# A change to a kernel

A Trainium2 kernel in raw Bass. Each change is traced through the code before it is run; then its result is given, and at the end why.

## The inputs

From the reference program:

~~~python
D_MODEL = 1024
BATCH = 1
SEQ = 256
DEPTH = 2
F32 = jnp.float32
EPS = 1e-6
MEM_LEN = 256
MAX_POS_OFFSET = 1024
SSM_WIDTH = 512
SSM_GROUP = 16
SSM_GROUPS = SSM_WIDTH // SSM_GROUP
SSM_STATE = 64
DT_MIN = 1e-3
DT_MAX = 1e-1
ATT_HEAD_DIM = 64
ATT_SLOTS = 4
DIL_PAIRS = ((128, 1), (512, 4), (2048, 16))
N_DIL = len(DIL_PAIRS)
ATT_HEADS = ATT_SLOTS * N_DIL
ATT_WIDTH = ATT_HEADS * ATT_HEAD_DIM
ATT_OUT = ATT_SLOTS * ATT_HEAD_DIM
BLOCK = 128
ROPE_THETA = 10000.0
X_HEADS = 4
X_HEAD_DIM = 128
X_WIDTH = X_HEADS * X_HEAD_DIM
N_BRANCH = 3
IN_COLS = SSM_WIDTH + 3 * ATT_WIDTH + X_WIDTH + N_BRANCH * D_MODEL
D_FF = 2816
N_EXPERTS = 8
TOP_K = 2
D_FF_EXPERT = 3584
N_DENSE = (DEPTH + 1) // 2
N_MOE = DEPTH // 2
kernel_name = 'hybrid_s5_dilated_memory_moe_block'
~~~

The reference program's inputs, by name, type and shape:

~~~text
x: float32 [1, 256, 1024]
mem: float32 [1, 256, 1024]
positions: int32 [1, 256]
norm_mix: float32 [2, 1024]
w_in: float32 [2, 1024, 6400]
ssm_a_re: float32 [2, 32, 64]
ssm_a_im: float32 [2, 32, 64]
ssm_log_dt: float32 [2, 32]
ssm_b_re: float32 [2, 32, 64, 16]
ssm_b_im: float32 [2, 32, 64, 16]
ssm_c_re: float32 [2, 32, 16, 64]
ssm_c_im: float32 [2, 32, 16, 64]
ssm_d: float32 [2, 512]
ssm_w_glu: float32 [2, 512, 1024]
w_ssm_out: float32 [2, 512, 1024]
att_q_norm: float32 [2, 64]
att_k_norm: float32 [2, 64]
w_att_out: float32 [2, 256, 1024]
norm_mem: float32 [2, 1024]
w_mem_kv: float32 [2, 1024, 1024]
mem_q_norm: float32 [2, 128]
mem_k_norm: float32 [2, 128]
w_mem_out: float32 [2, 512, 1024]
w_o: float32 [2, 1024, 1024]
norm_ffn: float32 [2, 1024]
ffn_w_gate: float32 [1, 1024, 2816]
ffn_w_up: float32 [1, 1024, 2816]
ffn_w_down: float32 [1, 2816, 1024]
moe_w_router: float32 [1, 1024, 8]
moe_w_gate: float32 [1, 8, 1024, 3584]
moe_w_up: float32 [1, 8, 1024, 3584]
moe_w_down: float32 [1, 8, 3584, 1024]
~~~

## The kernel

This version passes the check below. Parts that the changes do not touch are left out, as marked.

~~~python
import math
from contextlib import ExitStack
import numpy as np
import concourse.bass as bass
from concourse import mybir
F32 = mybir.dt.float32
F32R = mybir.dt.float32r
I32 = mybir.dt.int32
ALU = mybir.AluOpType
ACT = mybir.ActivationFunctionType
AX = mybir.AxisListType
P = 128
BANK = 512
# ... lines 14 to 21 left out
def decoder_trunk(nc, x_in, mem_in, positions, norm_mix, w_in, a_re, a_im, log_dt, b_re, b_im,
# ... lines 23 to 25 left out
    _, SEQ, D = x_in.shape
# ... lines 27 to 29 left out
    KD = D // P
# ... lines 31 to 53 left out
    TILE = 2048
    KT = TILE // BANK
    R = 3
    RM = 7
    H = 3
    KV_TILES, IN_FULL = 4, COLS // BANK
    MIX_TILES = KV_TILES + 2 * IN_FULL + 1 + 2 + 2 + 1 + 2 + 4
    NF = FF // 256
    FFN_TILES = 3 * NF
    NFE = FE // BANK
    MOE_TILES = 6 * NFE
    CAP, GROUP = 3 * 32, 32
    FIXED = 1
    SHORT = (FIXED, NE - 1)
    SORTED = NE - FIXED
    HALVES, BLOCK = 2 * NE, FE // 8
    WIDE = 4 * BLOCK
    RH, RD = KD + 2, 7
    DOWN_TILES = FE // 2 // (2 * P)
    HIDDEN = 2 * KD * HALVES - RD
    PLACE = [m % RH for m in range(HIDDEN)]
    ARRIVALS = [PLACE[:m + 1].count(PLACE[m]) for m in range(HIDDEN)]
    PRIOR = [max((i for i in range(m) if PLACE[i] == PLACE[m]), default=None) for m in range(HIDDEN)]
    def ring_index(n):
        return n if n < KD else n - RD
    def ring_tile(m):
        return m if m < KD else m + RD
    LANDED_USED = ring_tile(max(m for m in range(HIDDEN) if PLACE[m] < 3)) + 1
    assert BLOCK <= BANK and 2 * DOWN_TILES * 2 * P == FE and WIDE == 2 * DOWN_TILES * P
    assert COLS == IN_FULL * BANK + 256 and FF % 256 == 0 and FE % BANK == 0 and NF % 2 == 1
    assert FFN_TILES % H == 0 and MOE_TILES % RM == 0
    ctx = ExitStack()
    sems = {}
    def sem(name):
        if name not in sems:
            sems[name] = ctx.enter_context(nc.semaphore(name))
        return sems[name]
    def buffers(stack):
        return lambda name, shape, dt=F32: stack.enter_context(nc.sbuf_tensor(name, shape, dt))
    with ctx:
        sb = buffers(ctx)
        ps = ctx.enter_context(nc.psum_tensor("ps", [P, 8, BANK], F32))
        def renamed(name, shape, dt):
            with ExitStack() as place:
                return place.enter_context(nc.sbuf_tensor(name, shape, dt))
        sb("edge", [P, 224])
        x = sb("x", [P, C, D])
        end_halves = renamed("end_halves", [P, 2, BANK], F32R)
        end_hi, end_lo = end_halves[:, 0], end_halves[:, 1]
        h_hi = renamed("h_hi", [P, C, D], F32R)
        in_hi = renamed("in_hi", [P, KD, SEQ], F32R)
        h = sb("h", [P, C, D])
        xT_lo = renamed("xT_lo", [P, KD, SEQ], F32R)
        with ExitStack() as idle_hidden:
            buffers(idle_hidden)("hT_place", [P, WIDE])
            gates = buffers(idle_hidden)("gates", [P, 3, BLOCK])
            spare_place = buffers(idle_hidden)("spare_place", [P, WIDE])
        hT = sb("hT", [P, KD, SEQ])
        xT_hi = sb("xT_hi", [P, KD, SEQ], F32R)
        ring_lo = renamed("ring_lo", [P, R, TILE], F32R)
        with ExitStack() as idle_ring:
            aT_last = buffers(idle_ring)("aT_last", [P, 2, BANK], F32R)
            h_lo = buffers(idle_ring)("h_lo", [P, C, D], F32R)
            xe = buffers(idle_ring)("xe", [P, KD, 3 * P])
# ... lines 118 to 121 left out
        before = sb("before", [P, P])
# ... lines 123 to 137 left out
        with ExitStack() as idle_memory:
            memory_place = buffers(idle_memory)("memory_place", [P, WIDE])
        aT_end = renamed("aT_end", [P, 2 * DOWN_TILES, CAP], F32)
        memT = sb("memT", [P, KD, MEM])
        aT = renamed("aT", [P, 2 * DOWN_TILES, CAP], F32)
# ... lines 143 to 145 left out
        mix = ExitStack()
        mb = buffers(mix)
# ... lines 148 to 150 left out
        soT_hi = renamed("soT_hi", [P, KS, SEQ], F32R)
        mem_lo = renamed("mem_lo", [P, KD, MEM], F32R)
        uT = mb("uT", [P, KS, SEQ])
        soT_lo = renamed("soT_lo", [P, KS, SEQ], F32R)
        gT = mb("gT", [P, KS, SEQ])
        last_ring = ExitStack()
        ring_e = buffers(last_ring)("ring_e", [P, RM - 1, TILE])
        last_ring.close()
        ring_h = renamed("ring_h", [P, KD - 1, WIDE], F32)
        gT_hi = renamed("gT_hi", [P, KS, SEQ], F32R)
        bT = mb("bT", [P, NJ // 4, 2, P])
        gT_lo = renamed("gT_lo", [P, KS, SEQ], F32R)
# ... lines 163 to 174 left out
        early = ExitStack()
        eb = buffers(early)
# ... lines 177 to 184 left out
        ahead = ExitStack()
        ab = buffers(ahead)
# ... lines 187 to 195 left out
        first = ExitStack()
        sb1 = buffers(first)
# ... lines 198 to 200 left out
        late = ExitStack()
        lb = buffers(late)
        qkT = lb("qkT", [P, 2, HEADS // 2, SEQ])
        turned = renamed("turned", [P, 2, C, AW], F32)
# ... lines 205 to 211 left out
        ffn = ExitStack()
        fb = buffers(ffn)
        ring_d = renamed("ring_d", [P, RD, TILE], F32)
# ... lines 215 to 218 left out
        gate_act = fb("gate_act", [P, BANK])
        act_out = fb("act_out", [P, BANK])
        dense_only = ExitStack()
        hT_hi = buffers(dense_only)("hT_hi", [P, KD, SEQ], F32R)
        hT_lo = buffers(dense_only)("hT_lo", [P, KD, SEQ], F32R)
        dense_only.close()
        before_r = fb("before_r", [P, P], F32R)
        ones_r = fb("ones_r", [P, P], F32R)
        slot_ramp = fb("slot_ramp", [P, P])
        before_row = fb("before_row", [P, NE])
        limit = fb("limit", [P, NE])
        row_of = fb("row_of", [P, C, NE])
        own_row = fb("own_row", [P, C, NE])
        pick = fb("pick", [P, 2, C])
        row_i = fb("row_i", [P, 2, C], I32)
        weight = fb("weight", [P, 2, C])
        last_dispT = fb("last_dispT", [P, 2, C * P], F32R)
        acts = renamed("acts", [P, 3, BLOCK], F32)
        xe_hi = fb("xe_hi", [P, KD, P], F32R)
        xe_lo = fb("xe_lo", [P, KD, P], F32R)
        y_rows = renamed("y_rows", [P, D], F32)
        y_hi = fb("y_hi", [P, D], F32R)
        y_part = renamed("y_part", [P, D], F32)
        y_lo = fb("y_lo", [P, D], F32R)
        disp_plain = renamed("disp_plain", [P, C, 2, P], F32)
        disp = fb("disp", [P, C, 2, P], F32R)
        dispT = fb("dispT", [P, C * P], F32R)
        lg = fb("lg", [P, C, NE])
        cmp_ = fb("cmp", [P, 2, C, NE, NE])
        tie = fb("tie", [P, NE, NE])
        sel = fb("sel", [P, C, NE], F32R)
        rank = fb("rank", [P, C, NE])
        gate = fb("gate", [P, C, NE])
        slot_of = fb("slot_of", [P, C, NE + 1])
        rstat = fb("rstat", [P, 8])
        most = fb("most", [P, 1], I32)
        counts = fb("counts", [P, NE])
        place = fb("place", [P, SORTED])
        rank_at = fb("rank_at", [P, SORTED])
# ... lines 258 to 263 left out
        ffn.close()
        TURNS = MOE_TILES // RM
        def groups(e):
            return 2 if e in SHORT else 3
        def slots(e):
            return GROUP * groups(e)
        def first_row(e):
            return 1 + sum(slots(i) for i in range(e))
        slot_rows = nc.dram_tensor("slot_rows", [first_row(NE - 1), D], F32).ap()
        landed = ring_h[:].rearrange("p r n -> p (r n)")[:, 0:2 * C * D].rearrange("p (i c d) -> p i c d", c=C, d=D)
        def by_rows(t):
            return t.rearrange("(c p) d -> p c d", p=P)
        def gathers_before(pair):
            return pair
        def combines_before(e):
            return e - (NE - 1)
        def hidden_place(n):
            if KD <= n < KD + RD:
                r = (n - KD + 2) % RD
                return ring_d[:, r, 0:WIDE], (full_d[r], 16 * EARLIER[r])
            m = ring_index(n)
            return hidden_tile(PLACE[m]), (full_h[PLACE[m]], 16 * ARRIVALS[m])
        def hidden_tile(k):
            if k >= KD:
                return (spare_place[:], memory_place[:])[k - KD]
            return ring_h[:, k, :] if k < KD - 1 else hT[:].rearrange("p k t -> p (k t)")[:, 0:WIDE]
        def down_rounds(e):
# ... lines 291 to 296 stand in the diff
                       ((1, 0, 0), (1, 1, 2), (1, 1, 0), (1, 1, 1)))
        def taken_blocks(part):
            return range(part * KT, (part + 1) * KT)
        def last_rows_of(half):
            return slice(2 * GROUP * half, 2 * GROUP * (half + 1))
        def own_columns(e):
            return e % 3 * P
        def pair_at(h):
            return (h // 4 + 1, h % 2) if h % 4 in (2, 3) and h < HALVES - 4 else None
        def activations(h):
            return aT if h < HALVES - 1 else aT_end
        def by_quarters(t):
            return t.rearrange("p (b i j) -> p i b j", i=4, j=2 * GROUP)
# ... lines 310 to 357 left out
        def mix_tiles(l):
# ... lines 359 to 367 left out
            t += [blocks(w_att_out[l], 0, 2, 0, D)]
# ... lines 369 to 434 left out
        full_h = [sem(f"expert_tile_arrived_{r}") for r in range(RH)]
        FIRST_PASS = [PLACE.count(r) for r in range(RH)]
        full_d = [*full, *up_full, sem("last_place_arrived")]
        MIXED = BASE[1] + MIX_TILES
        PAIRS = [MIX_TILES + i for i in range(4)] + [MIX_TILES + 3 * f - 1 + i for f in range(2, NF) for i in range(2)]
        EARLIER = [len(range(r, MIXED, R)) for r in range(R)] + [sum(n % R == r for n in PAIRS) for r in range(R)] + [0]
        EARLIER = [count + 1 for count in EARLIER]
# ... lines 442 to 449 left out
        def load_matrices(queue, l):
            s = lparams
            for r, w in enumerate((b_re, b_im)):
                queue.dma_start(b_raws[l][:, r], w[l].rearrange("(j g) p c -> (g p) j c", g=2)).then_inc(s, 16)
            for r, w in enumerate((c_re, c_im)):
# ... lines 455 to 458 left out
        def _(sp):
            def load(n, src, shift=0, blocks_=None, cols_=slice(None)):
                if n >= R:
                    i = n - R if n < BASE[1] + R else n - R - BASE[1]
                    if MIX_TILES <= i and n < BASE[1] + R:
                        sp.wait_ge(sem("lo_ready"), i - MIX_TILES + 1 + R * shift)
                    else:
                        name, count = USES[i]
                        sp.wait_ge(sem(name), count + (0 if n < BASE[1] + R else {"columns_done": COL_TILES}.get(name, MIDDLE)))
                v = ring[:, n % R, :].rearrange("p (k n) -> p k n", k=blocks_ or src.shape[1])
                sp.dma_start(v[:, :, cols_], src).then_inc(full[n % R], 16)
                return v
            sp.dma_start(h[:], mem_in[0].rearrange("(c p) d -> p c d", p=P)).then_inc(sem("mem_loaded"), 16)
            for i, g in enumerate((norm_mix, norm_mem, norm_ffn)):
                sp.dma_start(par_rows[i * L * KD:(i + 1) * L * KD, :], g.rearrange("l (k p) -> (l k) p", p=P)).then_inc(
                    sem("par_loaded"), 16)
            o = 3 * L * KD
            for g, n in ((ssm_d, L * KS), (g_mq, L), (g_mk, L)):
                sp.dma_start(par_rows[o:o + n, :], g.rearrange("l (k p) -> (l k) p", p=P)).then_inc(sem("par_loaded"), 16)
# ... lines 478 to 481 left out
            sp.dma_start(x[:], x_in[0].rearrange("(c p) d -> p c d", p=P)).then_inc(sem("x_loaded"), 16)
            load(2, mix_tiles(0)[2])
            sp.dma_start(pos_i[:], positions.rearrange("o (c p) -> p (o c)", p=P)).then_inc(sem("pos_loaded"), 16)
            for l in range(L):
                for i, src in enumerate(mix_tiles(l)):
                    if l > 0 or i >= R:
                        load(BASE[l] + i, src)
                if l == 0:
                    n0 = MIX_TILES
                    def load_pair(n, f, half, shift=0):
# ... lines 492 to 495 left out
                        sp.dma_start(v[:, :, 256:BANK], up).then_inc(up_full[n % R], 16)
# ... lines 497 to 503 left out
                    with sp.Fori(2, NF) as f:
# ... lines 505 to 508 left out
            sp.dma_start(rt[:], router[0].rearrange("(k p) e -> p k e", p=P)).then_inc(sem("router_loaded"), 16)
            sp.wait_ge(sem("slot_used"), L * (UNITS + 2))
            sp.wait_ge(sem("probsT_ready"), L * UNITS)
            experts_at = list(range(FIXED))
            def load_order():
                sp.wait_ge(sem("routed"), 1)
                for i in range(SORTED):
                    experts_at.append(sp.value_load(order_i[0:1, i:i + 1], min_val=0, max_val=NE - 1))
            def load_hidden(n):
                in_ring = not KD <= n < KD + RD
                if in_ring and PRIOR[ring_index(n)] is not None:
                    sp.wait_ge(sem("hidden_tiles_used"), ring_tile(PRIOR[ring_index(n)]) + 1)
                elif n == KD - 1:
                    sp.wait_ge(sem("logits_done"), 1)
                elif n == KD:
                    sp.wait_ge(sem("merged_ready"), 2 * L)
                    sp.wait_ge(sem("mixer_hi_ready"), 2 * L * MIX_TILES)
                elif n == KD + RD - 2:
                    sp.wait_ge(sem("columns_done"), COL_TILES * L)
                t, k = n // (2 * KD), n % KD
                w, cols = (moe_gate, moe_up)[n // KD % 2], slice(t % 2 * WIDE, (t % 2 + 1) * WIDE)
                if t // 2 < FIXED:
                    src = w[0][t // 2, k * P:(k + 1) * P, cols]
                else:
                    src = w[0].rearrange("e k n -> (e k) n")[bass.ds(experts_at[t // 2] * D + k * P, P), cols]
                place, arrived = hidden_place(n)
                sp.dma_start(place, src).then_inc(arrived[0], 16)
            def load_down(n):
                if n >= RD:
                    sp.wait_ge(sem("down_tiles_used"), n - RD + 1)
                else:
                    sp.wait_ge(sem("hidden_tiles_used"), KD + (n - 2) % RD + 1)
                e, i = n // (2 * DOWN_TILES), n % (2 * DOWN_TILES)
                if e < FIXED:
                    src = moe_down[0][e, i * 2 * P:(i + 1) * 2 * P, :]
# ... lines 544 to 549 stand in the diff
                    load_down(DOWN_TILES * h + i)
            FIRST_LOADS = (*range(KD - 1), *range(KD, KD + RD - 2), KD - 1, *range(KD + RD - 2, 2 * KD))
            for t in range(HALVES):
                if t == 2 * FIXED:
                    load_order()
                for n in FIRST_LOADS if t == 0 else range(2 * KD * t, 2 * KD * t + KD):
                    load_hidden(n)
                if t >= 1:
                    load_downs(t - 1, 0)
                    for n in range(2 * KD * t + KD, 2 * KD * (t + 1)):
                        load_hidden(n)
                    load_downs(t - 1, 1)
            for part in range(2):
                load_downs(HALVES - 1, part)
            def load_e(p, e, src):
                sp.wait_ge(sem("lo_ready"), FFN_TILES + MOE_TILES * e + p - RM + 1)
                v = expert_tile(p).rearrange("p (k n) -> p k n", n=src.shape[2])
                sp.dma_start(v, src).then_inc(full_h[p % RM], 16)
            def moe_src(e, f, i):
                w = (moe_gate, moe_gate, moe_up, moe_up)[i]
                src = w[0].rearrange("e k n -> (e k) n")[
                    bass.ds(e * D + (i % 2) * KT * P, KT * P), bass.ds(f * BANK, BANK)]
                return src.rearrange("(k p) n -> p k n", p=P)
            def moe_down_src(e, f, i):
                src = moe_down[0].rearrange("e k n -> (e k) n")[
                    bass.ds(e * FE + f * BANK + i * 2 * P, 2 * P), :]
                return src.rearrange("(k p) n -> p k n", p=P)
            def expert_loads(e, turn):
                for i in range(4):
                    load_e(i, turn, moe_src(e, 0, i))
                for f in range(1, NFE):
                    for i in range(4):
                        load_e(6 * f - 2 + i, turn, moe_src(e, f, i))
                    for i in range(2):
                        load_e(6 * f + 2 + i, turn, moe_down_src(e, f - 1, i))
                for i in range(2):
                    load_e(MOE_TILES - 2 + i, turn, moe_down_src(e, NFE - 1, i))
            rows_out = out[0].rearrange("(c p) d -> p c d", p=P)
            for half in range(2):
                o = slice(half * BANK, (half + 1) * BANK)
                sp.wait_ge(sem("added"), 3 + 2 * half)
                sp.dma_start(rows_out[:, :, o], x[:, :, o]).then_inc(sem("stored"), 16)
# ... lines 592 to 598 stand in the diff
                sp.wait_ge(sem("added"), 1 + 4 * combines_before(3 * NE))
                sp.dma_start(rows_out, x[:]).then_inc(sem("stored"), 16)
                sp.wait_ge(sem("stored"), 16 * 3)
            sp.wait_ge(sem("stored"), 16 * 2)
        @block.gpsimd
        def _(pool):
            built = sem("pool_chain")
            n = [0]
            def chain(ins):
                n[0] += 1
                ins.then_inc(built, 1)
                pool.wait_ge(built, n[0])
            def ssm_zeros(l):
# ... lines 612 to 621 left out
            def second_input(l):
# ... lines 623 to 638 left out
                for r, (p, q, op) in enumerate(((g_re, g_im, ALU.subtract), (g_im, g_re, ALU.add))):
# ... lines 640 to 691 left out
            for l in range(L):
                for qk, g in enumerate((g_q, g_k)):
                    pool.dma_start(gqk[:, l, qk, :], g[l:l + 1, :].to_broadcast([P, HD])).then_inc(params, 16)
            def rsqrt_mean(dst, src, count, of, done, eps=EPS):
                pool.wait_ge(*of)
                chain(nc.gpsimd.tensor_scalar(src, src, 1.0 / count, eps, ALU.mult, ALU.add))
                nc.gpsimd.tensor_tensor(dst, src, half_neg[:, 0:src.shape[1]], ALU.pow).then_inc(done, 1)
            rsqrt_mean(rs[:, 0:C], ss[:, 0:C], D, (sem("mem_squared"), 1), sem("mem_rs"))
            for l in range(L):
                if l == 0:
                    second_input(0)
                rsqrt_mean(rs[:, 2:2 + C], ss[:, 2:2 + C], D, (sem("x_squared"), 2 * l + 1), sem("x_rs"))
# ... lines 704 to 728 left out
                    nc.gpsimd.tensor_tensor(w[:, :, 1, :], wc[:, :, 1, :], wp[:, :, 0, :], ALU.add).then_inc(
                        sem("states_ready"), 1)
                rsqrt_mean(flat(scale_mq), rm[:, 0].rearrange("p c h -> p (c h)"), 1, (sem("mq_squared"), l + 1),
                           sem("mq_rs"), XD * EPS)
                if l == L - 1:
                    pool.wait_ge(sem("x_squared"), 2 * L)
                    chain(nc.gpsimd.tensor_tensor(ss[:, 2:2 + C], ss[:, 2:2 + C], ss[:, 0:C], ALU.add))
                rsqrt_mean(rs[:, 2:2 + C], ss[:, 2:2 + C], D, (sem("x_squared"), 2 * l + 2), sem("x_rs"))
                if l == 0:
                    load_matrices(nc.gpsimd, 1)
                    ssm_zeros(1)
                    second_input(1)
                    second_output(1)
                    rotary_gains(1)
            def expert_rows():
                pool.wait_ge(sem("h_ready"), C + 1)
                chain(nc.gpsimd.memset(y_part[0:1, :], 0.0))
                pool.dma_start(slot_rows[0:1, :], y_part[0:1, :]).then_inc(sem("rows_stored"), 16)
                for e in range(NE - 1):
                    pool.wait_ge(sem("y_taken"), e + 1)
                    pool.dma_start(slot_rows[first_row(e):first_row(e + 1), :], y_rows[0:slots(e)]).then_inc(
                        sem("rows_stored"), 16)
                pool.wait_ge(sem("token_rows_known"), 1)
                pool.wait_ge(sem("rows_stored"), 16 * NE)
                pool.wait_ge(sem("hidden_tiles_used"), LANDED_USED)
                for i in range(2):
                    for c in range(C):
                        pool.indirect_dma_start(landed[:, i, c], None, slot_rows,
                                                bass.IndirectOffsetOnAxis(row_i[:, i, c:c + 1], 0)).then_inc(
                            sem("rows_landed"), 16)
            expert_rows()
        @block.tensor
        def _(pe):
            tr = [0]
# ... lines 763 to 825 left out
            def block_pairs(src, k0, k1, wait):
                for k in range(k0, k1, 2):
                    batch([src[:, c, (k + i) * P:(k + i + 1) * P] for i in range(2) for c in range(C)], wait)
# ... lines 829 to 831 left out
            def mixer(l):
# ... lines 833 to 891 left out
                def rotated_input(v):
# ... lines 893 to 898 left out
                    for r in range(2):
                        col = SEQ + r * HALF
                        for late in range(2):
                            for s, j in enumerate(visit_groups(v)):
# ... lines 903 to 918 left out
                def state_output(v):
# ... lines 920 to 923 left out
                    for m, by in enumerate((cT, cT2)):
                        for r in range(2):
                            for s, j in enumerate(visit_groups(v)):
# ... lines 927 to 946 left out
                def head_blocks(src, o, count, wait):
                    for i in range(0, count, 2):
                        batch([src[:, c, o + (i + d) * P:o + (i + d + 1) * P] for d in range(2) for c in range(C)], wait)
# ... lines 950 to 1073 left out
                w_hi, w_lo = split_weights(n + 2, D)
# ... lines 1075 to 1102 left out
            def dense():
# ... lines 1104 to 1120 left out
                def down(f, m, shift, first, end, between=None, lhs=(aT_hi, aT_lo)):
                    pe.wait_ge(sem("actT_ready"), f)
                    w_hi, w_lo = split_tile(m, D, shift)
# ... lines 1124 to 1173 left out
            def experts():
# ... lines 1175 to 1201 left out
                def gather(pair, half, bank=6, dispatches=3):
                    pe.wait_ge(sem("dispatch_ready"), pair + dispatches)
                    pe.wait_ge(sem("h_ready"), C + 1)
                    for k in range(half * KT, (half + 1) * KT):
                        o = ps[:, bank + k % KT // 2, k % 2 * 2 * P:(k % 2 + 1) * 2 * P]
                        for i, part_ in enumerate((h_hi, h_lo)):
# ... lines 1208 to 1230 left out
                def down(a, m, shift, first, end, between=None, lhs=(aT_hi, aT_lo), halves=False):
                    pe.wait_ge(sem("actT_ready"), a)
                    for i in range(2):
                        w_hi, w_lo = split_tile(m + i, D, shift)
# ... lines 1235 to 1251 left out
                def gather_rows(e):
                    pe.wait_ge(sem("dispatch_ready"), e // 2 + 2)
                    pe.wait_ge(sem("products_ready"), 1)
                    for half in range(2):
                        o = slice(half * BANK, (half + 1) * BANK)
                        for i, part_ in enumerate((h_hi, h_lo)):
# ... lines 1258 to 1261 left out
                def row_transposes(e, part):
                    for i, k in enumerate(taken_blocks(part)):
                        last = nc.tensor.transpose(ps[:, 6 + part, i * CAP:i * CAP + slots(e)],
# ... lines 1265 to 1272 left out
                def columns_product(h, banks):
                    e, own = h // 2, own_columns(h // 2)
                    for k in range(KD):
# ... lines 1276 to 1283 left out
                        place, arrived = hidden_place(n)
                        pe.wait_ge(*arrived)
                        w = by_quarters(place)
                        for g in range(groups(e)):
                            for i in range(4):
                                last = nc.tensor.matmul(ps[GROUP * i:GROUP * (i + 1), banks + g, 0:BLOCK].rearrange(
# ... lines 1290 to 1293 left out
                        last.then_inc(sem("hidden_tiles_used"), 1)
# ... lines 1295 to 1297 left out
                    elif h > 1:
                        pe.wait_ge(sem("products_ready"), h)
                    columns_product(h, 0)
                def up_columns(h):
                    if h > 0:
                        pe.wait_ge(sem("gates_ready"), h + 1)
                    columns_product(h, 4 if h == 0 else 0)
                def down_columns(h, part):
                    e = h // 2
                    pe.wait_ge(sem("aT_ready"), h + 1)
                    if h % 2 == 0 and part == 0 and e > 0:
                        pe.wait_ge(sem("y_taken"), e)
                    for i in ((0, 1, 2), (3, 4, 5, 6))[part]:
                        n = down_tiles[0]
                        down_tiles[0] += 1
# ... lines 1313 to 1326 stand in the diff
                    pe.wait_ge(sem("dispatch_ready"), NE // 2 + 2)
                    for half in range(2):
                        for c in range(C):
                            col = (half * C + c) * P
                            last = nc.tensor.transpose(ps[:, 2, col:col + P], disp_plain[:, c, half, :], ident[:])
                    last.then_inc(sem("dispatchT_done"), 1)
                def last_combine():
                    pe.wait_ge(sem("dispatchT_ready"), 1)
                    for c, half in ADD_BY_HALVES:
                        if (c, half) == (0, 0):
                            pe.wait_ge(sem("y_half_ready"), 1)
                        elif (c, half) == (0, 1):
                            pe.wait_ge(sem("y_ready"), 1)
# ... lines 1340 to 1344 left out
                def first_pass():
                    first_gather()
                    for h in range(HALVES):
# ... lines 1348 to 1366 left out
                    down_columns(HALVES - 1, 0)
                    down_columns(HALVES - 1, 1)
                    last_combine()
                def expert(pair, odd, last_one):
                    e = 2 * pair + odd - NE
                    ci = combines_before(2 * pair + odd)
# ... lines 1373 to 1378 left out
                    for c in range(C):
                        last = nc.tensor.transpose(ps[:, 3, c * P:(c + 1) * P], disp_plain[:, c, odd, :], ident[:])
# ... lines 1381 to 1391 left out
                    ahead_ = odd and not last_one
# ... lines 1393 to 1412 left out
                def first_gather():
                    pe.wait_ge(sem("dispatch_ready"), 1)
                    pe.wait_ge(sem("h_hi_ready"), C)
                    for half in range(2):
                        o = slice(half * BANK, (half + 1) * BANK)
                        for i, part_ in enumerate((h_hi, h_lo)):
# ... lines 1419 to 1439 left out
                with pe.If(busiest > CAP):
# ... lines 1441 to 1448 left out
        def _(act):
            emptied = [0]
            cols = [0]
            def from_batch(moves):
                act.wait_ge(sem("transposed"), emptied[0] + 1)
                for dst, src, scale in moves(ps[:, 4 + emptied[0] % 4, :]):
                    last = nc.scalar.activation(dst, src, ACT.Copy, scale=scale)
# ... lines 1456 to 1491 left out
            def sum_squares(slot, src, done, junk=h):
                for c in range(C):
                    last = nc.scalar.activation(junk[:, c, 0:D], src[:, c, :], ACT.Square,
# ... lines 1495 to 1511 left out
            def tables(l, pieces=range(2)):
                for piece in pieces:
                    j0, j1 = TABLE_PIECES[piece]
                    act.wait_ge(sem("phase_ready"), 2 * l + piece + 1)
# ... lines 1516 to 1518 left out
            def mixer(l):
# ... lines 1520 to 1625 left out
                def head_squares(src, o, dim, heads, sums, scrap, rows=range(C)):
                    for c in rows:
                        for hd in range(heads):
                            last = nc.scalar.activation(scrap(c, hd), src[:, c, o + hd * dim:o + (hd + 1) * dim],
# ... lines 1630 to 1765 left out
                def branch_gate(b, done):
                    o = slice(GATE0 + b * D, GATE0 + (b + 1) * D)
# ... lines 1768 to 1794 left out
            def hi_part(src, src_full, m, shift, after=True, up=None):
# ... lines 1796 to 1800 left out
                nc.scalar.activation(hi[:, m % H, :], src, ACT.Copy).then_inc(sem("hi_ready"), 1)
            def dense():
# ... lines 1803 to 1850 left out
                def from_next_batch(moves):
                    next_batches[0] += 1
                    act.wait_ge(sem("next_batch_done"), next_batches[0])
                    for dst, src, scale in moves(ps[:, 3, :]):
                        last = nc.scalar.activation(dst, src, ACT.Copy, scale=scale)
# ... lines 1856 to 1879 left out
            def experts():
                def split(p, e):
                    hi_part(expert_tile(p), (full_h[p % RM], 16 * (FIRST_PASS[p % RM] + TURNS * e + p // RM + 1)), FFN_TILES + p,
# ... lines 1883 to 1907 left out
                def gathered_high(pair, odd, half):
                    k = slice(half * KT, (half + 1) * KT)
                    act.wait_ge(sem("xe_scaled"), 2 * gathers_before(pair) + 1 + half)
                    nc.scalar.activation(xe_hi[:, k], xe[:, k, odd * P:(odd + 1) * P], ACT.Copy).then_inc(
                        sem("xe_hi_ready"), 1)
                def gate_silu(h):
                    act.wait_ge(sem("hidden_tiles_used"), 2 * KD * h + KD)
                    if h > 0:
                        act.wait_ge(sem("products_ready"), h)
                    n = groups(h // 2)
                    nc.scalar.activation(gates[:, 0:n], ps[:, 0:n, 0:BLOCK], ACT.Silu).then_inc(sem("gates_ready"), 1)
                def take_rows(e, part):
                    act.wait_ge(sem("rows_transposed"), 2 * (e - FIXED) + part + 1)
                    own = own_columns(e)
                    for i, k in enumerate(taken_blocks(part)):
                        last = nc.scalar.activation(xe[:, k, own:own + slots(e)],
                                                    ps[:, 6 + part, i * CAP:i * CAP + slots(e)], ACT.Copy,
                                                    scale=gains[:, 2, 1, k:k + 1])
                    last.then_inc(sem("xe_taken"), 1)
                def last_rows():
# ... lines 1928 to 1935 stand in the diff
                    act.wait_ge(sem("rows_gathered"), 2)
                    nc.scalar.activation(xe[0:slots(0), KT:KD, 2 * P:3 * P],
                                         ps[0:slots(0), 7, :].rearrange("p (k j) -> p k j", j=P), ACT.Copy).then_inc(
                        sem("xe_taken"), 1)
                    for h in range(HALVES):
                        gate_silu(h)
                        if h == 1:
                            for part in range(2):
                                take_rows(FIXED, part)
                    last_rows()
                def expert(pair, odd, last_one):
                    e = 2 * pair + odd - NE
                    ci = combines_before(2 * pair + odd)
# ... lines 1949 to 1972 left out
                    if not last_one:
                        act.wait_ge(sem("split_used"), M + s0 + MOE_TILES - 4)
                        for half in range(2):
                            gathered_high(pair + odd, 1 - odd, half)
# ... lines 1977 to 1979 left out
                    rest = slice(0, D)
                    if last_one:
                        rest = slice(BANK, D)
# ... lines 1983 to 2002 left out
                with act.If(busiest > CAP):
# ... lines 2004 to 2010 left out
        def _(dve):
# ... lines 2012 to 2014 left out
            def chain(ins):
                n[0] += 1
                ins.then_inc(done, 1)
                dve.wait_ge(done, n[0])
# ... lines 2019 to 2027 left out
            def weights_low(l, count=1):
                for _ in range(count):
# ... lines 2030 to 2032 left out
                    for half, o in enumerate(TILE_HALVES):
# ... lines 2034 to 2062 left out
            def scale_rows(dst, src, r0):
                for c in range(C):
                    last = V.tensor_scalar(dst[:, c, :], src[:, c, :], rs[:, r0 + c:r0 + c + 1], None, ALU.mult)
# ... lines 2066 to 2079 left out
            def constants():
                dve.wait_ge(sem("consts_ready"), 1)
                V.tensor_copy(ramp[:], ramp_i[:])
                for c in range(C):
                    for i, g in enumerate((1, 2)):
# ... lines 2085 to 2127 left out
            def state_matrices(l):
# ... lines 2129 to 2136 left out
                for r, (p, q, op) in enumerate(((f_re, f_im, ALU.subtract), (f_im, f_re, ALU.add))):
# ... lines 2138 to 2145 left out
            def even(t):
                return t.rearrange("p (k m) -> p m k", m=2)[:, 0, :]
            def table_turns():
                for j in range(NJ):
                    last = V.tensor_scalar(costab[:, j, :], even(ramp[:]), spT[:, 2, j:j + 1], ROUND, ALU.mult, ALU.add)
                chain(last)
                chain(V.tensor_scalar(flat(costab), flat(costab), ROUND, None, ALU.subtract))
            def table_coarse(l, between=None):
                dve.wait_ge(sem("b2_bar_ready"), l + 1)
                for j in range(NJ):
                    if j == NJ // 2 and between is not None:
                        between()
                    last = V.scalar_tensor_tensor(out=sintab[:, j, :], in0=even(ramp[:]), scalar=spT[:, 3, j:j + 1],
# ... lines 2159 to 2162 left out
            def table_fine(between=None):
                for j in range(NJ):
                    if j == NJ // 2 and between is not None:
                        between()
                    last = V.scalar_tensor_tensor(out=sintab[:, j, :], in0=even(ramp[:]), scalar=spT[:, 0, j:j + 1],
# ... lines 2168 to 2198 left out
            def ssm(l):
                if l > 0:
                    weights_low(l)
                for v in range(NV):
# ... lines 2203 to 2221 left out
                    for s, j in enumerate(visit_groups(v)):
# ... lines 2223 to 2245 left out
            def attention_inputs(l):
# ... lines 2247 to 2251 left out
                def rotate(i, rows=range(C)):
# ... lines 2253 to 2255 left out
                    for c in rows:
                        if l == 0 and i == 0:
                            dve.wait_ge(sem("queries_normed"), c + 1)
                        for r, t in enumerate((a, b)):
# ... lines 2260 to 2284 left out
                if l == 0:
                    for c, done_ in enumerate(("first_keys_ready", "qk_ready")):
# ... lines 2287 to 2355 left out
            def gate_of(b, half):
                return z[:, :, GATE0 + b * D + half * BANK:GATE0 + b * D + (half + 1) * BANK]
# ... lines 2358 to 2381 left out
            def last_residual():
                pair = 2 * (cols[0] % 2)
                dve.wait_ge(sem("first_rows_mixed"), 1)
                V.tensor_tensor(x[:, 0, BANK:D], ps[:, pair, :], x[:, 0, BANK:D], ALU.add)
                dve.wait_ge(sem("columns_done"), cols[0] + 1)
                for q in range(2):
                    o = slice(q * BANK // 2, (q + 1) * BANK // 2)
                    xo = x[:, 1, BANK:D][:, o]
# ... lines 2390 to 2417 left out
            def lo_part(src, m, shift):
                dve.wait_ge(sem("hi_ready"), m + 1 + shift)
                last = V.tensor_tensor(lo[:, m % H, :], src, hi[:, m % H, :].bitcast(F32), ALU.subtract)
# ... lines 2421 to 2530 left out
            def expert_order():
# ... lines 2532 to 2556 left out
                V.memset(spill[:], float(CAP))
# ... lines 2558 to 2561 left out
                chain(V.tensor_scalar(spill[:, others], spill[:, others], float(CAP), None, ALU.add))
# ... lines 2563 to 2609 left out
            def experts():
# ... lines 2611 to 2622 left out
                def gathered_low(e, odd, half):
                    k = slice(half * KT, (half + 1) * KT)
                    dve.wait_ge(sem("xe_hi_ready"), 2 * e + 1 + half)
                    V.tensor_tensor(xe_lo[:, k], xe[:, k, odd * P:(odd + 1) * P], xe_hi[:, k].bitcast(F32),
# ... lines 2627 to 2629 left out
                def add_rows(e_here, e, order=ADD_BY_ROWS, by=gate):
                    ci = combines_before(e)
                    dve.wait_ge(sem("added"), 4 * ci + 1)
                    for i, (c, half) in enumerate(order):
# ... lines 2634 to 2638 left out
                def product(h):
                    dve.wait_ge(sem("hidden_tiles_used"), 2 * KD * (h + 1))
# ... lines 2641 to 2643 left out
                    for g in range(n):
                        up, gate_ = (t.rearrange("p (b j k) -> p b k j", j=GROUP, k=2)
                                     for t in (ps[:, bank + g, 0:BLOCK], gates[:, g]))
                        last = V.tensor_tensor(acts[:, g].rearrange("p (b k j) -> p b k j", k=2, j=GROUP), up, gate_,
                                               ALU.mult)
                    last.then_inc(sem("products_ready"), 1)
                    dve.wait_ge(sem("products_ready"), h + 1)
                    if 0 < h < HALVES - 1:
                        dve.wait_ge(sem("down_tiles_used"), DOWN_TILES * h)
                    V.transpose(activations(h)[:].rearrange("p b (g s) -> p g b s", g=3)[:, 0:n],
                                acts[:, 0:n].rearrange("p g (b j) -> p g b j", j=GROUP)).then_inc(sem("aT_ready"), 1)
                def expert_rows(e):
                    dve.wait_ge(sem("down_tiles_used"), 2 * DOWN_TILES * (e + 1))
                    dve.wait_ge(sem("rows_stored"), 16 * (e + 1))
                    third = slice(2 * GROUP, 3 * GROUP)
                    for half in range(2):
                        o = slice(half * BANK, (half + 1) * BANK)
                        even, odd = (slice(GROUP * q, GROUP * (q + 1)) for q in (
                            down_quarter(half, 2, 0), down_quarter(half, 2, 1)))
                        if groups(e) == 3:
                            chain(V.tensor_copy(y_part[even, o], ps[odd, 4 + half, :]))
                            last = V.tensor_tensor(y_rows[third, o], ps[even, 4 + half, :], y_part[even, o], ALU.add)
                        if half == 0:
                            last = V.tensor_copy(y_rows[0:2 * GROUP, o], ps[0:2 * GROUP, 4, :])
                        else:
                            for g in range(2):
                                q = down_quarter(1, g, 0)
                                last = V.tensor_copy(y_rows[GROUP * g:GROUP * (g + 1), o],
                                                     ps[GROUP * q:GROUP * (q + 1), 5, :])
                    last.then_inc(sem("y_taken"), 1)
                def add_token_rows():
                    dve.wait_ge(sem("rows_landed"), 16 * 2 * C)
                    for i in range(2):
                        for c in range(C):
                            last = V.scalar_tensor_tensor(x[:, c, :], landed[:, i, c], weight[:, i, c:c + 1], x[:, c, :],
                                                          ALU.mult, ALU.add)
                        chain(last)
                def clear_last_rows():
                    dve.wait_ge(sem("rows_stored"), 16 * NE)
# ... lines 2683 to 2695 left out
                def last_rows():
                    y = ps[:, 4:6, :].rearrange("p b n -> p (b n)")
                    for half, (high, low) in enumerate((("y_half_hi_ready", "y_half_ready"), ("y_hi_ready", "y_ready"))):
# ... lines 2699 to 2719 left out
                def first_pass():
                    dispatch(0, own=range(FIXED))
                    normed_rows_low(1)
                    for half in range(2):
                        k = slice(half * KT, (half + 1) * KT)
                        dve.wait_ge(sem("gathered"), half + 1)
                        V.tensor_tensor(xe[:, k, 0:slots(0)],
                                        ps[:, 6 + half, 0:KT * CAP].rearrange("p (k t) -> p k t", t=CAP)[:, :, 0:slots(0)],
# ... lines 2728 to 2732 left out
                    for h in range(HALVES):
                        e, odd = h // 2, h % 2
                        if odd == 0 and e % 2 == 1 and e < NE - 1:
# ... lines 2736 to 2740 left out
                        if h == HALVES - 2:
                            last_dispatch()
                        product(h)
                        if odd == 0 and e > 0:
# ... lines 2745 to 2748 left out
                def expert(e_here, pair, odd, first_one, last_one):
                    e = 2 * pair + odd - NE
                    ci = combines_before(2 * pair + odd)
# ... lines 2752 to 2755 left out
                    if not first_one:
                        add_rows(e_here - 1, 2 * pair + odd - 1)
# ... lines 2758 to 2762 left out
                    ahead_ = odd and not last_one
# ... lines 2764 to 2779 left out
                    if not last_one:
                        for half in range(2):
                            gathered_low(e + 1, 1 - odd, half)
                        for i in range(2):
                            split(i, e + 1)
                    rest = slice(0, D)
                    y = ps[:, 4:6, :].rearrange("p b n -> p (b n)")
                    if last_one:
                        rest = slice(BANK, D)
# ... lines 2789 to 2794 left out
                    if last_one:
                        add_rows(e_here, 2 * pair + odd, ADD_BY_HALVES)
# ... lines 2797 to 2816 left out
                with dve.If(busiest > CAP):
# ... lines 2818 to 2853 left out
~~~

## The check

Each version is built for the chip and then run in the instruction-level simulator with its race detector on. The run must end, and the outputs must be finite and agree with the reference within bounds. A version can fail by a data race, a semaphore race, a deadlock, NaN or inf, wrong values, a read of memory that it has not written, or a refusal by the build. The simulator fills memory that was never written with NaN and refuses most reads of bytes that still belong to an earlier tile.

## Change 1, to the kernel above

~~~diff
--- before.py
+++ after.py
@@ -291,6 +291,9 @@
             return DOWN_ROUNDS if groups(e) == 3 else SHORT_ROUNDS
         def down_quarter(n, group, odd):
             return (3, 1)[n] if odd and group == 2 else (group + 2 * n) % 4
+        LAST_PIECES = ((0, slice(0, D)), (1, slice(0, BANK)), (1, slice(BANK, D)))
+        LAST_ROUNDS = (((0, 0, 0), (0, 0, 1), (0, 1, 0), (0, 1, 1)),
+                       ((1, 0, 0), (1, 0, 1)), ((1, 1, 0), (1, 1, 1)))
         SHORT_ROUNDS = tuple(tuple((odd, half, g) for half in range(2) for g in range(2)) for odd in range(2))
         DOWN_ROUNDS = (((0, 0, 0), (0, 0, 1), (0, 0, 2), (0, 1, 1)),
                        ((0, 1, 2), (1, 0, 1), (0, 1, 0), (1, 0, 2)),
@@ -544,6 +547,11 @@
                 else:
                     src = moe_down[0].rearrange("e k n -> (e k) n")[bass.ds(experts_at[e] * FE + i * 2 * P, 2 * P), :]
                 src = src.rearrange("(p k) n -> p k n", k=2)
+                if n == DOWN_TILES * HALVES - 1:
+                    for odd, o in LAST_PIECES:
+                        sp.dma_start(ring_d[:, n % RD, :].rearrange("p (k n) -> p k n", n=D)[:, odd, o],
+                                     src[:, odd, o]).then_inc(full_d[n % RD], 16)
+                    return
                 sp.dma_start(ring_d[:, n % RD, :].rearrange("p (k n) -> p k n", n=D), src).then_inc(full_d[n % RD], 16)
             def load_downs(h, part):
                 for i in ((0, 1, 2), (3, 4, 5, 6))[part]:
@@ -592,7 +600,7 @@
             sp.wait_ge(sem("routed"), 1)
             busiest = sp.value_load(most[0:1, 0:1])
             with sp.If(busiest > CAP):
-                sp.wait_ge(sem("down_tiles_used"), DOWN_TILES * HALVES)
+                sp.wait_ge(sem("down_tiles_used"), DOWN_TILES * HALVES + 1)
                 for again in range(2):
                     with sp.Fori(0, NE) as e:
                         expert_loads(e, e + NE * again)
@@ -1313,14 +1321,21 @@
                         first, end = n % (2 * DOWN_TILES) == 0, n % (2 * DOWN_TILES) == 2 * DOWN_TILES - 1
                         pe.wait_ge(full_d[n % RD], 16 * (EARLIER[n % RD] + n // RD + 1))
                         w = ring_d[:, n % RD, :].rearrange("p (k n) -> p k n", n=D)
-                        for round_ in down_rounds(e):
+                        final = n == DOWN_TILES * HALVES - 1
+                        for piece, round_ in enumerate(LAST_ROUNDS if final else down_rounds(e)):
+                            if final and piece > 0:
+                                pe.wait_ge(full_d[n % RD], 16 * (EARLIER[n % RD] + n // RD + 1 + piece))
                             for q, (odd, half, g) in enumerate(round_):
+                                if final:
+                                    q = down_quarter(half, g, odd)
                                 only = g == 2
                                 last = nc.tensor.matmul(ps[GROUP * q:GROUP * (q + 1), 4 + half, :],
                                                         activations(h)[:, 2 * i + odd, GROUP * g:GROUP * (g + 1)],
                                                         w[:, odd, half * BANK:(half + 1) * BANK],
                                                         start=first and (only or odd == 0),
                                                         stop=end and (only or odd == 1), skip_group_check=True)
+                            if final and piece == 1:
+                                last.then_inc(sem("down_tiles_used"), 1)
                         last.then_inc(sem("down_tiles_used"), 1)
                 def last_dispatch():
                     pe.wait_ge(sem("products_ready"), HALVES)
@@ -1928,8 +1943,8 @@
                     act.wait_ge(sem("dispatchT_done"), 1)
                     nc.scalar.activation(flat(last_dispT), ps[:, 2, :], ACT.Copy).then_inc(sem("dispatchT_ready"), 1)
                     act.wait_ge(sem("rows_stored"), 16 * NE)
-                    act.wait_ge(sem("down_tiles_used"), DOWN_TILES * HALVES)
                     for half, done in enumerate(("y_half_hi_ready", "y_hi_ready")):
+                        act.wait_ge(sem("down_tiles_used"), DOWN_TILES * HALVES + half)
                         o, r = slice(half * BANK, (half + 1) * BANK), last_rows_of(half)
                         nc.scalar.activation(y_hi[r, o], ps[r, 4 + half, :], ACT.Copy).then_inc(sem(done), 1)
                 def first_pass():
~~~

### Trace

1. Hunks, in diff order.
- Helpers: adds `LAST_PIECES` (three column pieces of a down tile) and `LAST_ROUNDS` (three groups of matmuls).
- `load_down`: for n = `DOWN_TILES * HALVES - 1`, one DMA into `ring_d[:, n % RD]` becomes three, each with `.then_inc(full_d[n % RD], 16)`.
- sp slow path: the wait on `down_tiles_used` rises by one.
- PE `down_columns`: the last tile uses `LAST_ROUNDS`, recomputes `q`, waits again on `full_d` before pieces 1 and 2, and increments `down_tiles_used` after piece 1 and at the end. PSUM banks 4 and 5.
- ACT `last_rows`: the wait on `down_tiles_used` moves into the loop as `DOWN_TILES * HALVES + half`.

2. Numbers. FE = 3584, so `DOWN_TILES` = 3584 / 2 / 256 = 7. NE = 8, `HALVES` = 16, RD = 7. The last n is 111, in expert e = 111 // 14 = 7. The slot is 111 % 7 = 6, so the semaphore is `full_d[6]`, "last_place_arrived". `EARLIER[6]` is 0 + 1 = 1, and n // RD = 15.

3. Are shapes and addresses of the pieces legal? `src` after the rearrange is [128, 2, 1024]. `[:, odd, o]` gives [128, 1024], [128, 512], [128, 512], and the destination view gives the same. The partition dimension stays first, rows are contiguous, and the three pieces cover all 2048 floats per partition without overlap. Neither side is cast, so the SP queue may issue them. `D` and `BANK` exist before `LAST_PIECES`.

4. May the pieces overwrite a tile still in use? Before the split, `sp.wait_ge(sem("down_tiles_used"), n - RD + 1)` waits for 105. Tile 104 sits in the same slot 6, and its matmuls give increment 105. All earlier tiles still give one increment each, so the wait covers all three DMAs.

5. Is the matmul placement unchanged? `SHORT = (1, 7)`, so `groups(7)` is 2 and the old rounds were `SHORT_ROUNDS`: q = 0, 1 for half 0 and q = 2, 3 for half 1. Now `down_quarter(half, g, odd)` gives (g + 2 * half) % 4: 0, 1 in bank 4 and 2, 3 in bank 5. These are the same. `LAST_ROUNDS` holds eight triples, each (odd, half, g) once.

Flags: n % 14 = 13, so `first` is false and `end` is true. Start is false everywhere, and stop is true for odd = 1, as before. Activations are read at `2 * i + odd` with i = 6, hence 12 and 13 of the 14 blocks. No value changes: the order of adds per output element remains odd 0 then odd 1.

6. Does piece order match the data? Round 0 reads `w[:, 0, ...]` for both halves, which is the first DMA. Round 1 reads `w[:, 1, 0:512]`, the second. Round 2 reads `w[:, 1, 512:1024]`, the third. The mapping is right provided each wait proves its own DMA.

7. Consumption counts. Tiles 0 to 110 give 111. After piece 1 the count is 112, and after piece 2 it is 113. The if-branch increment goes on the matmul of round 1, and `last` is then rebound by round 2, so no instruction carries both. The slow-path wait is 112 + 1 = 113, which is reached. ACT waits for 112, then 113. DVE `product` waits for at most 7 * 14 = 98, and `expert_rows(e)` with e up to 6 for 98. Neither sees the extra count. Nothing printed hangs.

8. Does ACT read a bank that PE still writes? At 112, round 1 has finished bank 4: its last matmuls there are (1, 0, 0) and (1, 0, 1). TensorE matmuls complete in program order, so the increment on (1, 0, 1) covers round 0 as well. ACT reads `ps[0:64, 4]` for half 0 while PE may write `ps[64:128, 5]`. The banks differ, and the PSUM page states collisions per bank and quadrant. For half 1, ACT waits for 113 and reads `ps[64:128, 5]` after round 2. DVE's low parts are in left-out lines; the printed names suggest they follow `y_half_hi_ready`, but their waits are not visible. Nothing printed collides.

9. Can the waits on `full_d[6]` tell the pieces apart? Before these loads, the settled value is 16 * (1 + 15) = 256, since PE waited for that at tile 104 and used it, and sp waited for 105. From there the three DMAs are issued back to back: the loop over `LAST_PIECES` has no wait between trips. Each adds 16, towards 304.

PE waits are 16 * (1 + 15 + 1) = 272 before round 0, 288 before round 1 (piece 1) and 304 before round 2.

Each DMA's 128-partition outer dimension spreads it over 16 engines, each posting +1 after its own data. The Trainium skill's DMA page (why a DMA increments by 16) says that with two DMAs in flight on one semaphore, an early completion of the later one can fill the count for the earlier, with stale partitions seen on trn2. Its remark on HWDGE ordering says completion is not FIFO per issuing engine.

A concrete schedule: thirteen engines finish piece 0 and three of those also finish piece 1. The count is 256 + 13 + 3 = 272, and PE starts round 0 while three engines' partitions of `w[:, 0, :]` still hold tile 104. Likewise 288 can be met by 15 + 9 + 8.

10. Does anything else close this? A separate order between pieces would need sp to wait between the DMAs or a different semaphore per piece. `full_d[n % RD]` is the same object in all three, and sp returns straight after. Only 304, the full total, is unambiguous. Elsewhere in the printed lines, a second part of a tile has its own semaphore (`.then_inc(up_full[n % R], 16)`), and shared ones such as `stored` are awaited at full totals, so no printed mechanism separates pieces on one semaphore.

Correction to step 6: the mapping holds only in intent. The waits 272 and 288 do not identify which increments met them.

11. Weighing. Indices, banks, start and stop flags and the new totals hold. The fault is the two partial waits on a semaphore with three unordered DMAs in flight. It is present on every run: the increments of different DMAs can meet the wait at 272. It also implies a possible unordered read of `ring_d` slot 6, which would be reported as a data race (and on a chip could show as wrong values), but the ambiguous wait comes first. Forecast: the race detector should report a semaphore race on `last_place_arrived`. The remaining doubt is whether the simulator treats DMAs of one queue as completing in order.

Verdict before the run: it fails with a semaphore race (chance of passing: 14 in 100).

### Result

The version failed with a semaphore race.

~~~text
SemaphoreRace: PE (I-12128) waits for semaphore $119 last_place_arrived >= 272, which can be met by SP (I-2215) (incremented it to 272) and also by SP (I-2225) (incremented it to 304): on hardware the wait may pass after either.
~~~

## Trying a fix

Step 9 found it: the three loads share `last_place_arrived`. PE's I-12128 waits for 272; SP's I-2215 brings the count to 272 and SP's I-2225 to 304. Each later piece needs its own semaphore, awaited at its full 16.

~~~diff
--- before.py
+++ after.py
@@ -549,7 +549,8 @@
                 src = src.rearrange("(p k) n -> p k n", k=2)
                 if n == DOWN_TILES * HALVES - 1:
-                    for odd, o in LAST_PIECES:
+                    for piece, (odd, o) in enumerate(LAST_PIECES):
+                        arrived = full_d[n % RD] if piece == 0 else sem(f"last_piece_{piece}_arrived")
                         sp.dma_start(ring_d[:, n % RD, :].rearrange("p (k n) -> p k n", n=D)[:, odd, o],
-                                     src[:, odd, o]).then_inc(full_d[n % RD], 16)
+                                     src[:, odd, o]).then_inc(arrived, 16)
                     return
                 sp.dma_start(ring_d[:, n % RD, :].rearrange("p (k n) -> p k n", n=D), src).then_inc(full_d[n % RD], 16)
@@ -1325,5 +1326,5 @@
                         for piece, round_ in enumerate(LAST_ROUNDS if final else down_rounds(e)):
                             if final and piece > 0:
-                                pe.wait_ge(full_d[n % RD], 16 * (EARLIER[n % RD] + n // RD + 1 + piece))
+                                pe.wait_ge(sem(f"last_piece_{piece}_arrived"), 16)
                             for q, (odd, half, g) in enumerate(round_):
                                 if final:
~~~

Piece 0 alone now raises `last_place_arrived` from 256 to 272, and pieces 1 and 2 each raise a separate semaphore to 16, so each PE wait proves exactly one load. The matmul order and the totals 112 and 113 of `down_tiles_used` stay. Two more semaphores are needed, which should fit. The remaining risk is a left-out DVE line that reads bank 5 after only the count of 112. A pass is likely. Chance of passing: 88 in 100.

The patched version passed the check.

The run confirms that the two piece semaphores build and that the race on `last_place_arrived` is gone; the patched version was not run on a chip. The patch cures the fault. It keeps all three loads in flight, the three rounds and both increments, and gives up only two more semaphores. No second place to mend shows in the printed lines. The forecast's DVE read of bank 5 was a guess at left-out lines; no race was reported there.

## Why change 1 failed

The rule is the one on the Trainium skill's DMA page: each DMA posts +1 per engine and the engines finish independently, so with several DMAs in flight on one semaphore only the full total proves arrival.

Before the change each slot had one load in flight. `load_down` waited for the slot's last use before it issued the next load, on `hidden_tiles_used` for the first seven down tiles and on `down_tiles_used` after them, so each count on `full_d` stood for one load.

On a chip. Round 0 may multiply partitions that still hold tile 104 (not run).

The trace in hindsight. The forecast was right. Step 9 decided it, with 256 before the pieces, and its schedules hold when recounted: 256 + 13 + 3 = 272 and 256 + 15 + 9 + 8 = 288. Step 6 was conditional and stands; step 10 adds that its condition, that each wait proves its own DMA, is not met. The doubt left in step 11, whether the simulator treats DMAs of one queue as completing in order, is settled: it does not rely on that order here. Step 8 left the waits of DVE's low parts open, since those lines are left out; the patched version passed with them unchanged. The unordered read of `ring_d` named in step 11 was not reported, as the run stopped at the semaphore. In the patched version each wait covers its own piece, so that read is ordered.

To carry over. When several DMAs in flight together are awaited one at a time, as the pieces of a split load are, check that each partial wait is on a semaphore that none of the others increments; on a semaphore that they share only the full total proves arrival.
